# A change to a kernel

A Trainium2 kernel in raw Bass. Each change is traced through the code before it is run; then its result is given, and at the end why.

## The inputs

From the reference program:

~~~python
D_MODEL = 2048
BATCH = 1
SEQ = 256
DEPTH = 2
N_MEM = 256
W_MEM = D_MODEL // 4
W_CONV = (D_MODEL - W_MEM) // 2
W_DIFF = D_MODEL - W_MEM - W_CONV
W_MIX = W_CONV + W_DIFF + W_MEM
CONV_GROUP_DIM = 128
CONV_GROUPS = W_CONV // CONV_GROUP_DIM
CONV_WIDTH = 3
DIFF_V_DIM = 128
DIFF_HALF_DIM = 64
DIFF_HEADS = W_DIFF // DIFF_V_DIM
MEM_HEAD_DIM = 128
MEM_HEADS = W_MEM // MEM_HEAD_DIM
Q_BLOCK = 128
EPS = 1e-6
SPLIT_SIZES = (W_CONV, W_CONV, W_CONV, W_CONV,
               W_DIFF, W_DIFF, W_DIFF, W_DIFF,
               W_MEM, W_MEM)
IN_COLS = sum(SPLIT_SIZES)
DEPTH_2 = 1
HEAD_DIM_A = 64
HQ_A = 16
HKV_A = 4
GQA_GROUP = HQ_A // HKV_A
WINDOW = 128
ROPE_THETA = 10000.0
H_B = 4
DK_B = D_MODEL // 2 // H_B
DV_B = D_MODEL // H_B
GK_RANK = 16
GK_NORMALIZER = 16.0
CHUNK = 64
D_FF = ((8 * D_MODEL // 3 + 255) // 256) * 256
Q_A = HQ_A * HEAD_DIM_A
KV_A = HKV_A * HEAD_DIM_A
QK_B = H_B * DK_B
V_B = H_B * DV_B
IN_COLS_2 = sum(SPLIT_SIZES_2)
def setup_inputs(seed=0):
    out = dict(first_inputs(seed))
    for name, value in second_inputs(seed + 1).items():
        if name != "x":
            out[name + "_2"] = value
    return out
def setup_inputs(seed=0):
    import zlib
    import numpy as np
    out = dict(_drawn_inputs(seed))
    spreads = {}
    factors = {'conv_b': 5.091,
     'diff_q_norm_g': 6.739,
     'diff_k_norm_g': 6.667,
     'lambda_q1': 4.217,
     'lambda_q2': 2.691,
     'lambda_k2': 3.854,
     'diff_head_norm_g': 7.338,
     'mem_norm_g': 8.0,
     'mem_q_norm_g': 8.0,
     'mem_k_norm_g': 8.0,
     'mix_norm_pre_2': 6.053,
     'mix_norm_post_2': 44.014,
     'attn_sinks_2': 64.0,
     'b_gk_2': 5.108,
     'gla_norm_2': 42.31,
     'ffn_norm_pre_2': 36.432,
     'ffn_norm_post_2': 53.999,
     'conv_b_2': 36.984}
    for name, (base, spread) in spreads.items():
        noise = np.random.default_rng([zlib.crc32(name.encode()), seed]).standard_normal(out[name].shape)
        drawn = base * np.exp(spread * noise) if base else spread * noise
        out[name] = jnp.asarray(drawn.astype(out[name].dtype))
    for name, factor in factors.items():
        out[name] = (out[name] * factor).astype(out[name].dtype)
    return out
~~~

## The kernel

This version passes the check below. Parts that the changes do not touch are left out, as marked.

~~~python
from contextlib import ExitStack
import numpy as np
import concourse.bass as bass
from concourse import mybir
F32, F32R, I32 = mybir.dt.float32, mybir.dt.float32r, mybir.dt.int32
ALU, ACT = mybir.AluOpType, mybir.ActivationFunctionType
AX_X = mybir.AxisListType.X
P = 128
T = 256
D = 2048
KT = D // P
EPS = 1e-6
# ... lines 13 to 17 left out
RING = 4
# ... lines 19 to 21 left out
MOD_STEPS = [
    ("mem1", 6), ("qkv0", 20), ("out0", 16), ("qkv1", 20), ("out1", 12), ("q_a", 8), ("kv_a", 4),
# ... lines 24 to 30 left out
INPUTS = [
    "x", "mem", "norm_g", "w_in", "conv_w", "conv_b", "diff_q_norm_g", "diff_k_norm_g",
# ... lines 33 to 38 left out
PARAM_ROWS = {}
# ... lines 40 to 51 left out
PARAM_GROUPS = 7
GROUP_ROWS = [sum(r for g, _, r in PARAM_ROWS.values() if g == k) for k in range(PARAM_GROUPS)]
# ... lines 54 to 62 left out
GLA_HEADS, GLA_DV_T, GLA_DK_T, GK_RANK, GK_DIV = 4, 4, 2, 16, 16.0
# ... lines 64 to 67 left out
class Stage:
    def __init__(self, name, source, per_pair, pairs, body, inputs, kind, dst, tiles=2,
# ... lines 70 to 80 left out
        assert pairs % body == 0 and self.units % RING == 0
# ... lines 82 to 98 left out
def make_plan(d):
# ... lines 100 to 105 left out
    mem_in = []
    for l in range(DEPTH):
        mem_in.append(split_input())
        s.append(Stage(f"mem{l}", columns(d["w_mem_kv"][l], 0), 4, 4, 2, mem_in[l], "plain", MEM_KV,
                       rstd=0))
    x_in, y_in = [], []
    for l in range(DEPTH):
        x_in.append(split_input())
        w = d["w_in"][l]
        for name, first, pairs, beside, unit in (
                ("qkv", D_Q, 10, None, 0), ("heads_a", D_G + 2, 6, "diff", 0),
                ("heads_b", A_X, 6, "diff", 3), ("heads_c", A_C, 6, "mem", 0)):
            s.append(Stage(name.replace("_", str(l)) if beside else f"{name}{l}",
                           columns(w, P * first), 4, pairs, 2, x_in[l], "plain", first,
# ... lines 120 to 155 left out
    for stage in s:
        unit, pair = stage.place(unit, pair)
    by_name = {stage.name: stage for stage in s}
    for name, then, inside in (("mem0", "mem1", 4), ("mem1", "x0", 4), ("out0", "x1", 3),
# ... lines 160 to 164 left out
    for stage, following in zip(s, s[1:] + [None]):
        stage.next = following
    plan = Plan()
    place_modulation(plan, s, by_name)
    plan.stages, plan.s, plan.mem_in, plan.x_in, plan.y_in = s, by_name, mem_in, x_in, y_in
    plan.h2, plan.oa_in, plan.ob_in, plan.m_in, plan.f_in = h2, oa_in, ob_in, m_in, f_in
    return plan
def place_modulation(plan, stages, by_name):
    units = []
    for name, steps in MOD_STEPS:
        stage = by_name[name]
# ... lines 176 to 181 left out
    plan.mod_steps, plan.mod_sums, plan.mod_adds = {}, {}, {}
    for n, unit in enumerate(units):
        plan.mod_steps.setdefault(unit, []).append(n)
        if n % KT == KT - 1:
            total = unit + 2
            stage = next(stage for stage in stages if total < end_unit(stage))
            heads = stage.beside in ("diff", "mem", "win")
# ... lines 189 to 193 left out
    plan.loads, plan.unit_load, plan.step_load = [], {}, {}
# ... lines 195 to 198 left out
    for unit in range(RING):
        load_unit(unit)
    for unit in range(end_unit(stages[-1])):
        load_unit(unit + RING)
# ... lines 203 to 207 left out
class Chain:
    def __init__(self, engine, sem):
        self.engine, self.sem, self.done = engine, sem, 0
    def link(self, instruction):
        instruction.then_inc(self.sem, 1)
        self.done += 1
        self.engine.wait_ge(self.sem, self.done)
def wait_from_zero(engine, sem, value):
    if value > 0:
        engine.wait_ge(sem, value)
# ... lines 218 to 220 left out
def program_sync(sp, k):
    d = k.inputs
# ... lines 223 to 229 stand in the diff
        dst = k.ROWS[row:row + rows, group, :]
        if name in ("diff_q_norm_g", "diff_k_norm_g"):
            for half in range(2):
                sp.dma_start(dst[:, 64 * half:64 * half + 64],
                             d[name]).then_inc(k.rows_landed, 16)
# ... lines 235 to 239 left out
        elif len(source.shape) == 2:
            source = source.rearrange("a n -> (a n)")
# ... lines 242 to 247 stand in the diff
    by_unit = {}
    for stage in k.stages:
# ... lines 250 to 252 left out
    def load(r):
        if r >= RAWS:
            what, n = k.plan.loads[r - RAWS]
            sp.wait_ge(k.split_ready if what == "unit" else k.mod_used, n + 1)
        what, n = k.plan.loads[r]
        if what == "step":
            block, kt = n // KT, n % KT
            sp.dma_start(k.RAWMOD[:, r % RAWS, :],
# ... lines 261 to 264 left out
        stage, j, q = by_unit[n]
# ... lines 266 to 270 left out
        sp.dma_start(raw, stage.source(j, q)).then_inc(k.landed[r % RAWS], 16)
    s = k.plan.s
    for r in range(len(k.plan.loads)):
        if r == RING:
            load_tokens(d["x"], KT, k.x_landed)
        if r == k.plan.unit_load[s["out1"].unit0 + s["out1"].units]:
            sp.wait_ge(k.unit_out, units_of(2))
            sp.dma_start(k.SINKS[:, :], d["attn_sinks_2"].rearrange("a n -> (a n)")
                         .partition_broadcast(P)).then_inc(k.small_landed, 16)
            sp.dma_start(k.POSI[:, :], d["positions_2"]).then_inc(k.small_landed, 16)
        if r == k.plan.unit_load[s["q_b"].unit0]:
            sp.wait_ge(k.trig_ready, 1)
            sp.dma_start(k.WUP[:, :], d["w_gk_up_2"][0]).then_inc(k.wup_landed, 16)
        load(r)
    sp.wait_ge(k.out_ready, 2)
    sp.wait_ge(k.out_ready_dve, 2)
    sp.dma_start(k.out[0].rearrange("(r p) n -> p r n", p=P),
                 k.TOKENS[0][:, :, :]).then_inc(k.stored, 16)
    sp.wait_ge(k.stored, 16)
def pe_stage(pe, k, stage):
    operand = k.AH if stage.inputs is None else k.XH
    def turn(i, last):
        for b in range(stage.body):
            bank0 = 2 * ((stage.pair0 + b) % 2)
            wait_from_zero(pe, k.evacuated, i * stage.body + (stage.pair0 + b - 1))
            for q in range(stage.per_pair):
                w = b * stage.per_pair + q
                if stage.inputs is not None and b == 0:
                    need = q + 1 if stage.kind != "ffn" else 2 * (q % 2) + 2
                    pe.wait_ge(k.xh_ready, stage.inputs + need)
                if stage.inputs is None and b == 0:
                    pe.wait_ge(k.evacuated, stage.pair0 - UK * (stage.per_pair - q - 1))
                pe.wait_ge(k.split_ready, i * stage.units + (stage.unit0 + w + 1))
                for kc in range(UK):
                    for h in range(stage.tiles):
# ... lines 306 to 309 left out
                        bank, x = k.ACC[:, bank0 + s], operand[:, tile]
                        cols = slice(h * P, h * P + P)
                        pe.matmul(bank, k.WH[:, w % RING, kc, cols], x, start=tile == 0,
                                  stop=False)
                        mm = pe.matmul(bank[:, 0:T], k.WL[:, w % RING, kc, cols], x[:, 0:T],
                                       start=False, stop=tile == tiles - 1)
                mm.then_inc(k.unit_done, 1)
                if stage.unit0 + i * stage.units + w in k.plan.mod_sums:
# ... lines 318 to 330 stand in the diff
                    pe.wait_ge(k.mk_ready, 2)
                if stage.name == "out1" and (i, w) == (1, 7):
                    pe_rotary(pe, k)
                if stage.norm is not None and b % 2 == 1 and q == 1 and i * stage.body + b > 1:
                    presummed_sums(pe, k, stage.norm, (i * stage.body + b) // 2 - 1)
                if stage.sums_last is not None and w == 1 and i == 0:
                    chunk_sums(pe, k, stage.sums_last, 3)
    stage_turns(stage, turn)
    if stage.norm is not None and stage.norm != 2:
        chunk_sums(pe, k, stage.norm, 3)
def act_split(act, k, stage, i, w):
    slot, width = w % RING, P * stage.tiles
    unit = stage.unit0 + i * stage.units + w
    r = k.plan.unit_load[unit]
    act.wait_ge(k.landed[r % RAWS], 16 * (r // RAWS + 1))
    wait_from_zero(act, k.unit_done, unit - RING + 1)
    act.activation(k.WH[:, slot, :, 0:width], k.RAW[:, r % RAWS, :, 0:width],
                   ACT.Copy).then_inc(k.hi_ready, 1)
def dve_split(dve, k, stage, i, w):
    slot, width = w % RING, P * stage.tiles
    unit = stage.unit0 + i * stage.units + w
    dve.wait_ge(k.hi_ready, unit + 1)
    dve.tensor_tensor(k.WL[:, slot, :, 0:width],
# ... lines 354 to 363 stand in the diff
    elif stage.next is not None:
        split(engine, k, stage.next, 0, w + RING - stage.units)
def act_stage(act, k, stage, chain):
    def gate(i, b, q):
        f = i * stage.body + (stage.dst + b)
        bank = 2 * ((stage.pair0 + b) % 2)
        if q == 1:
            act.wait_ge(k.unit_done, i * stage.units + (stage.unit0 + b * stage.per_pair + 2))
            act.wait_ge(k.evacuated, i * stage.body + (stage.pair0 + b))
            act.activation(k.HIGH[:, 0, :], k.ACC[:, bank, T:2 * T],
                           ACT.Copy).then_inc(k.gate_high, 1)
# ... lines 375 to 377 left out
    def turn(i, last):
        for b in range(stage.body):
            for q in range(stage.per_pair):
                split_ahead(act, k, stage, i, b * stage.per_pair + q, last, act_split)
                act_beside(act, k, stage, i, b * stage.per_pair + q, chain)
                if stage.kind == "ffn":
                    gate(i, b, q)
                if stage.norm is not None and b % 2 == 0 and q == 2 and i * stage.body + b > 0:
# ... lines 386 to 401 stand in the diff
                    act_rotary(act, k)
                if last and b == stage.body - 1 and q < stage.inside and stage.then:
                    act_input_chunk(act, k, k.preps[stage.then], q)
# ... lines 405 to 408 left out
            act.activation(k.HIGH[:, first:stage.tiles],
                           k.ACC[:, bank + first:bank + stage.tiles, T:2 * T],
                           ACT.Copy).then_inc(k.high_ready, 1)
    stage_turns(stage, turn)
    if stage.then is not None:
        for c in range(stage.inside, k.preps[stage.then].chunks):
            act_input_chunk(act, k, k.preps[stage.then], c)
    if stage.norm is not None:
        act_squares(act, k, stage.norm, 3, end_pair(stage))
def dve_stage(dve, k, stage, chain):
    def evacuate(i, b):
        j = i * stage.body + b
        bank = 2 * ((stage.pair0 + b) % 2)
        low, high = k.ACC[:, bank:bank + stage.tiles, 0:T], k.HIGH[:, 0:stage.tiles]
        dve.wait_ge(k.high_ready, i * stage.body + (stage.pair0 + b + 1))
        if stage.rstd is not None:
# ... lines 425 to 436 left out
        elif stage.kind == "ffn":
            value(i, b, j, low, high)
# ... lines 439 to 460 left out
        chain.link(dve.scalar_tensor_tensor(out=cv, in0=u[:, 1:1 + T], scalar=column(taps[1]),
                                            in1=cv, op0=ALU.mult, op1=ALU.add))
        dve.scalar_tensor_tensor(out=cv, in0=u[:, 0:T], scalar=column(taps[0]), in1=cv,
                                 op0=ALU.mult, op1=ALU.add).then_inc(done, 1)
    def gate(i, b):
# ... lines 466 to 469 left out
        causal_conv(0, f, k.ACC[:, bank, 0:T], k.HIGH[:, 0, :], k.gate_conv)
    def value(i, b, j, low, high):
# ... lines 472 to 475 left out
        value = k.CV[:, 1, :]
        chain.link(dve.tensor_tensor(value, value, k.SG[:, :], ALU.mult))
        hi, lo = (k.AH[:, bass.ds(j, 1), s * T:s * T + T].rearrange("p a t -> p (a t)")
                  for s in range(2))
        chain.link(dve.tensor_scalar(hi, value, 1.0, None, ALU.mult))
        dve.tensor_tensor(lo, value, hi.bitcast(F32), ALU.subtract).then_inc(k.evacuated, 1)
    def turn(i, last):
        for b in range(stage.body):
            for q in range(stage.per_pair):
                w = b * stage.per_pair + q
                split_ahead(dve, k, stage, i, w, last, dve_split)
                if stage.kind == "ffn" and q == 2:
                    gate(i, b)
                if stage.norm is not None and b % 2 == 0 and q == 3 and i * stage.body + b > 0:
                    dve_presum(dve, k, stage.norm, (i * stage.body + b) // 2 - 1, chain)
                if w == 7:
                    dve_next_squares(dve, k, stage, i, last)
                unit = stage.unit0 + i * stage.units + w
# ... lines 494 to 501 stand in the diff
                    dve_rotary(dve, k)
                if stage.name == "out1" and (i, w) == (2, 2):
# ... lines 504 to 506 left out
                if last and b == stage.body - 1 and q < stage.inside and stage.then:
                    dve_input_chunk(dve, k, k.preps[stage.then], q)
            evacuate(i, b)
    stage_turns(stage, turn)
    if stage.then is not None:
        for c in range(stage.inside, k.preps[stage.then].chunks):
            dve_input_chunk(dve, k, k.preps[stage.then], c)
def squares_of(k, n, c):
    first = {1: 24, 6: 40}.get(n, SQUARES) + 4 * c
    return k.PR[:, first:first + 4, :]
def sums_of(k, n):
    return k.OU[:, 1, 0:T] if n in (1, 5) else k.SC[:, 0, 0:T]
def rstd_of(k, n):
    return (k.RSTDM if n == 0 else k.RSTD)[:, :]
def chunk_sums(pe, k, n, c):
    pe.wait_ge(k.squared, 4 * n + c + 1)
    for f in range(4):
        mm = pe.matmul(sums_of(k, n), k.ONES[:, :], squares_of(k, n, c)[:, f, :],
                       start=c + f == 0, stop=c + f == 6)
# ... lines 526 to 532 stand in the diff
    chain.link(dve.tensor_tensor(squares[:, 0:2, :], squares[:, 0:2, :], squares[:, 2:4, :],
                                 ALU.add))
    dve.tensor_tensor(squares[:, 0, :], squares[:, 0, :], squares[:, 1, :],
# ... lines 536 to 543 stand in the diff
    source = k.Y if n in (0, 4, 6) else k.X
    act.activation(squares_of(k, n, c), source[:, 4 * c:4 * c + 4, :],
                   ACT.Square).then_inc(k.squared, 1)
def act_rstd(act, k, n, chain):
    out = rstd_of(k, n)
    act.wait_ge(k.summed, n + 1)
    chain.link(act.activation(out, sums_of(k, n), ACT.Ln, scale=1.0 / D, bias=k.EPS[:, 0:1]))
# ... lines 551 to 557 stand in the diff
def act_input_chunk(act, k, prep, c):
    input_waits(act, k, prep, c)
    if prep.scaled is not None:
        act.wait_ge(k.scaled, 4 * prep.scaled + c + 1)
    if prep.gain is None:
        f = 4 * c
        for first, count in prep.chunk(c):
            last = act.activation(k.XH[:, f:f + count, 0:T], k.PR[:, first:first + count, :],
                                  ACT.Copy)
            f += count
        last.then_inc(k.hi_input, 1)
        return
    for f in range(4 * c, 4 * c + 4):
        if prep.shift is None:
            last = act.activation(k.XH[:, f, 0:T], prep.source(k)[:, f, :], ACT.Copy,
                                  scale=prep.gain(k)[:, f:f + 1])
        else:
            last = act.activation(k.XH[:, f, 0:T], k.PR[:, SCALED + f, :], ACT.Identity,
                                  bias=prep.shift(k)[:, f:f + 1])
    last.then_inc(k.hi_input, 1)
# ... lines 578 to 584 left out
def dve_input_chunk(dve, k, prep, c):
    dve.wait_ge(k.hi_input, prep.first + c + 1)
    if prep.gain is None:
        f = 4 * c
        for first, count in prep.chunk(c):
            last = dve.tensor_tensor(k.XH[:, f:f + count, T:2 * T],
                                     k.PR[:, first:first + count, :],
                                     k.XH[:, f:f + count, 0:T].bitcast(F32), ALU.subtract)
            f += count
        last.then_inc(k.xh_ready, 1)
        return
    for f in range(4 * c, 4 * c + 4):
        hi = k.XH[:, f, 0:T].bitcast(F32)
        if prep.shift is None:
            last = dve.scalar_tensor_tensor(out=k.XH[:, f, T:2 * T], in0=prep.source(k)[:, f, :],
                                            scalar=prep.gain(k)[:, f:f + 1], in1=hi,
                                            op0=ALU.mult, op1=ALU.subtract)
        else:
            last = dve.scalar_tensor_tensor(out=k.XH[:, f, T:2 * T], in0=k.PR[:, SCALED + f, :],
                                            scalar=prep.shift(k)[:, f:f + 1], in1=hi,
                                            op0=ALU.add, op1=ALU.subtract)
    last.then_inc(k.xh_ready, 1)
def act_input(act, k, prep):
    for c in range(prep.chunks):
        act_input_chunk(act, k, prep, c)
def dve_input(dve, k, prep):
    if prep.scaled is not None:
        dve_scale_chunk(dve, k, prep, 0)
    for c in range(prep.chunks):
        if prep.scaled is not None and c + 1 < prep.chunks:
            dve_scale_chunk(dve, k, prep, c + 1)
        dve_input_chunk(dve, k, prep, c)
# ... lines 617 to 621 left out
def make_preps(plan):
# ... lines 623 to 626 left out
    def prep(first, free, ready=None, chunks=4, norm=None, scaled=None, source=None, gain=None,
             shift=None, chunk=None):
        return Prep(first, plan.s[free] if free else None, chunks, norm, scaled, source, gain,
                    shift, chunk, ready)
# ... lines 631 to 633 left out
        return lambda c: [(first + 4 * c, 4)]
    def mixed(c):
# ... lines 636 to 645 stand in the diff
        "y1": prep(plan.y_in[1], "heads1c", lambda k, c: [(k.branches_ready, min(c, 1) + 3)],
                   chunk=mixed),
# ... lines 648 to 658 left out
def scores_operands(k, kind, c, b, m):
    rows = slice(0, P) if kind == "mem" else slice(64 * c, 64 * c + 64)
    q = k.QN[rows, c if kind == "mem" else 0, P * b:P * b + P]
    keys = k.MK[:, 4 * m.layer + 2 * m.unit + c, :] if kind == "mem" else k.KN[rows, 0, :]
    return q, keys
def pe_scores(pe, k, kind, u, m=None):
    pe.wait_ge(k.qk_ready, u + 1)
    if kind == "mem":
        pe.wait_ge(k.mk_ready, m.layer + 1)
    for c in range(2):
        for b in range(2):
            q, keys = scores_operands(k, kind, c, b, m)
            mm = pe.matmul(k.SC[:, c, b * T:b * T + T], q, keys, start=True, stop=True)
    mm.then_inc(k.scores_ready, 1)
def pe_turn_probs(pe, k, kind, u):
    pe.wait_ge(k.probs_ready, u + 1)
    wait_from_zero(pe, k.unit_out, u)
    for c in range(1 if kind == "diff" else 2):
        for kc in range(2):
            for b in range(2):
                first = kc * T + b * P
                mm = pe.transpose(k.SC[:, c, first:first + P],
                                  k.PROB[:, 2 * c + b, kc * P:kc * P + P], k.IDENT[:, :])
    if kind != "mem":
        for kc in range(2):
            mm = pe.transpose(k.OU[:, 1, kc * P:kc * P + P], k.VS[:, kc * P:kc * P + P],
                              k.IDENT[:, :])
    mm.then_inc(k.turned, 1)
def pe_values(pe, k, kind, u, m=None):
    pe.wait_ge(k.turns_copied, u + 1)
    for c in range(1 if kind == "diff" else 2):
        for kc in range(2):
            if kind == "mem":
# ... lines 692 to 698 left out
            mm = pe.matmul(out, v, k.TURNED[:, c, kc * T:kc * T + T], start=kc == 0, stop=kc == 1)
    mm.then_inc(k.pv_ready, 1)
def pe_unit_norm(pe, k, kind, u):
    pe.wait_ge(k.qk_squared, u + 1)
    wait_from_zero(pe, k.turns_copied, u)
    pe.matmul(k.SC[:, 0, :], (k.HALVES if kind == "diff" else k.ONES)[:, :], k.SQ[:, :, :],
# ... lines 705 to 711 left out
def act_exps(act, k, kind, u, sinks=None):
    scale = {"diff": DIFF_SCALE, "mem": MEM_SCALE, "win": WIN_SCALE}[kind]
    act.wait_ge(k.maxed, u + 1)
    for g in range(4):
        source = k.SC[:, g // 2, (g % 2) * T:(g % 2) * T + T] if kind == "mem" else k.PROB[:, g, :]
# ... lines 717 to 723 left out
def act_copy_turned(act, k, kind, u):
    act.wait_ge(k.turned, u + 1)
    if kind == "diff":
        act.activation(k.TURNED[:, 0, :], k.SC[:, 0, :], ACT.Copy)
    else:
        last = act.activation(k.TURNED[:, :, :], k.SC[:, :, :], ACT.Copy)
    if kind != "mem":
        last = act.activation(k.VT[:, :], k.OU[:, 1, 0:T], ACT.Copy)
    last.then_inc(k.turns_copied, 1)
def dve_maxima(dve, k, kind, u, chain, head=None):
    scale = {"diff": DIFF_SCALE, "mem": MEM_SCALE, "win": WIN_SCALE}[kind]
    dve.wait_ge(k.scores_ready, u + 1)
    if kind == "mem":
# ... lines 737 to 751 left out
def dve_probs(dve, k, kind, u, chain, layer=0):
# ... lines 753 to 772 left out
def unit_beside(stage, i):
    if stage.beside == "diff":
        return i + (units_of(stage.layer) + stage.first)
    if stage.beside == "mem":
# ... lines 777 to 780 left out
def pe_beside(pe, k, stage, i, w):
# ... lines 782 to 784 left out
    if u is None:
# ... lines 786 to 799 left out
    elif w == 7 and kind == "diff":
        pe.wait_ge(k.o_squared, i + (DIFF_T * stage.layer + stage.first + 1))
        pe.matmul(k.OU[:, 1, 0:T], k.ONES[:, :], k.TURNED[:, 1, 0:T], start=True,
                  stop=True).then_inc(k.o_summed, 1)
def act_beside(act, k, stage, i, w, chain):
    if stage.beside == "gla":
        act_linear_step(act, k, stage.first + i, w, chain)
    if stage.beside == "mem" and i == MEM_T // 2:
        act_mix_step(act, k, stage, w)
    u, kind = unit_beside(stage, i), stage.beside
    if u is None:
# ... lines 811 to 813 left out
    elif w == 4 and kind == "mem" and i == 0:
# ... lines 815 to 822 left out
    elif w == 6 and kind == "mem" and i == 1:
# ... lines 824 to 834 left out
def dve_beside(dve, k, stage, i, w, chain):
    if stage.beside == "gla":
        dve_linear_step(dve, k, stage.first + i, w, chain)
    if stage.beside == "mem" and i == MEM_T // 2:
        dve_mix_step(dve, k, stage.layer, w, chain)
    u, kind, l = unit_beside(stage, i), stage.beside, stage.layer
    if u is None:
# ... lines 842 to 849 left out
        dve_maxima(dve, k, kind, u, chain, head=head)
    elif w == 3 + late:
        dve_probs(dve, k, kind, u, chain, layer=l)
# ... lines 853 to 859 left out
def pe_memory_keys(pe, k, l):
    pe.wait_ge(k.mk_squared, l + 1)
    pe.wait_ge(k.rstd_ready, 2)
    for c in range(2):
        pe.matmul(k.SC[:, c, :], k.ONES[:, :], k.MKSQ[:, 2 * c:2 * c + 2, :], start=True, stop=True)
    for h in range(MEM_T):
        for kc in range(2):
            mm = pe.transpose(k.OU[:, kc, h * P:h * P + P],
                              k.PR[:, MEM_KV + MEM_T + h, kc * P:kc * P + P], k.IDENT[:, :])
    mm.then_inc(k.mk_summed, 1)
def act_memory_keys(act, k, l, chain):
    act.wait_ge(k.mk_summed, l + 1)
    chain.link(act.activation(k.MKRS[:, :, :], k.SC[:, :, :], ACT.Ln, scale=1.0 / P,
                              bias=k.EPS[:, 0:1]))
    act.activation(k.MV[:, l, :, :], k.OU[:, :, :], ACT.Copy)
    act.activation(k.MKRS[:, :, :], k.MKRS[:, :, :], ACT.Exp,
                   scale=-0.5).then_inc(k.mk_rstd, 1)
def dve_key_squares(dve, k, l):
    keys = k.PR[:, MEM_KV:MEM_KV + MEM_T, :]
    dve.wait_ge(k.evacuated, end_pair(k.plan.s[f"mem{l}"]))
    dve.tensor_tensor(k.MKSQ[:, :, :], keys, keys, ALU.mult).then_inc(k.mk_squared, 1)
def dve_memory_keys(dve, k, l):
    keys = k.PR[:, MEM_KV:MEM_KV + MEM_T, :]
    dve.wait_ge(k.mk_rstd, l + 1)
    for h in range(MEM_T):
        last = dve.scalar_tensor_tensor(
            out=k.MK[:, MEM_T * l + h, :], in0=keys[:, h, :], scalar=k.param("mem_k_norm_g", l),
            in1=k.MKRS[:, h // 2, (h % 2) * T:(h % 2) * T + T], op0=ALU.mult, op1=ALU.mult)
    last.then_inc(k.mk_ready, 1)
    dve.wait_ge(k.mk_ready, l + 1)
# ... lines 890 to 980 left out
def dve_outputs(dve, k, kind, n, u, l):
# ... lines 982 to 986 left out
    else:
        dve.wait_ge(k.pv_ready, u + 1)
        if kind == "mem":
# ... lines 990 to 1021 left out
def pe_decays(pe, k):
# ... lines 1023 to 1025 left out
    for t in range(GLA_T):
        mm = pe.matmul(gates_psum(k, t), k.WUP[:, t * P:t * P + P], k.GKL[0:GK_RANK, :],
                       start=True, stop=True)
    mm.then_inc(k.decay_logits, 1)
def pe_linear_step(pe, k, h, w):
    if w == 5:
        pe.wait_ge(k.gla_ready, h + 1)
        for e in range(GLA_DV_T):
            for tb in range(2):
                mm = pe.transpose(k.OU[:, tb, e * P:e * P + P],
                                  k.PR[:, V_B + 4 * h + e, tb * P:tb * P + P], k.IDENT[:, :])
# ... lines 1037 to 1040 left out
        for c, first in ((0, 0), (1, 3), (2, None)):
            later = 3 - c
            for d in range(2):
                q = (k.QIN[:, d, 3 * CHUNK:] if first is None else
                     k.QFAR[:, d, first * CHUNK:(first + later) * CHUNK])
                mm = pe.matmul(gla_scores(k, c, c + 1, later),
                               k.KEND[:, d, c * CHUNK:c * CHUNK + CHUNK], q, start=d == 0,
                               stop=d == 1)
        mm.then_inc(k.gla_turned, 1)
    elif w == 8:
        pe.wait_ge(k.gla_copied, h + 1)
        pe.wait_ge(k.gla_masked, h + 1)
        for e in range(GLA_DV_T):
            out = k.OU[:, e // 2, (e % 2) * T:(e % 2) * T + T]
            pe.matmul(out, k.VTOK[:, 0, e * P:e * P + P], k.AT[:, 0:T], start=True, stop=False)
            mm = pe.matmul(out[:, P:T], k.VTOK[:, 1, e * P:e * P + P], k.AT[:, T:T + P],
                           start=False, stop=True)
        mm.then_inc(k.gla_out, 1)
    elif w == 11:
        pe.wait_ge(k.gla_presummed, h + 1)
        pe.matmul(k.SC[:, 0, 0:T], k.ONES[:, :], k.OSQ[:, 0, :], start=True,
# ... lines 1062 to 1065 left out
def act_decays(act, k, chain):
# ... lines 1067 to 1072 left out
    act.activation(k.GTMP[:, :, :], k.GTMP[:, :, :], ACT.Ln,
                   bias=k.ONES[:, 0:1]).then_inc(k.softplus_ready, 1)
def act_linear_step(act, k, h, w, chain):
# ... lines 1076 to 1086 left out
    elif w == 5:
        act.wait_ge(k.gla_turned, h + 1)
        act.activation(k.VTOK[:, :, :], k.OU[:, :, :], ACT.Copy).then_inc(k.gla_copied, 1)
# ... lines 1090 to 1165 left out
def act_gate(act, k, name, first, function, sem):
    act.wait_ge(k.evacuated, end_pair(k.plan.s[name]))
    for c in range(4):
        tiles = k.PR[:, first + 4 * c:first + 4 * c + 4, :]
        act.activation(tiles, tiles, function).then_inc(sem, 1)
# ... lines 1171 to 1177 left out
def dve_post_norm(dve, k, n, derived, chain):
    dve.wait_ge(k.rstd_ready, n + 1)
    for c in range(4):
# ... lines 1181 to 1185 left out
        tiles = slice(4 * c, 4 * c + 4)
        dve.tensor_tensor(k.X[:, tiles, :], k.X[:, tiles, :], k.Y[:, tiles, :],
# ... lines 1188 to 1205 stand in the diff
    for f in range(4):
        for b in range(2):
            source = k.TOKENS[r // 4][:, b, (4 * (r % 4) + f) * P:(4 * (r % 4) + f + 1) * P]
            first = (f % 2) * T + b * P
            mm = pe.transpose(target[:, f // 2, first:first + P], source, k.IDENT[:, :])
    mm.then_inc(k.turned_in, 1)
# ... lines 1212 to 1226 stand in the diff
def act_copy_in(act, k, r):
# ... lines 1228 to 1234 stand in the diff
    act.wait_ge(k.lambda_sums, 1)
    act.activation(k.LAME[:, :], k.LAMS[:, :], ACT.Exp).then_inc(k.small_act, 1)
def dve_start(dve, k, chain):
    dve.memset(k.EPS[:, :], EPS).then_inc(k.eps_ready, 1)
    for h in range(DIFF_T):
# ... lines 1240 to 1252 stand in the diff
                                 op0=ALU.subtract, op1=ALU.subtract)
        last = dve.tensor_scalar(k.HEADG[:, l:l + 1], k.param("diff_head_norm_g", l),
# ... lines 1255 to 1269 left out
def pe_modulation(pe, k, block, stage, head):
# ... lines 1271 to 1274 left out
    for c in range(MOD_COLS // P):
        mm = pe.matmul(modulation_sums(k)[:, c:c + 1], k.MODACC[:, c * P:c * P + P],
                       k.ONES[:, 0:1], start=True, stop=True)
    mm.then_inc(k.mod_sum, 1)
def modulation_sums(k):
    return k.OU[:, 1, 2 * T - MOD_COLS // P:2 * T]
def dve_modulation_sums(dve, k, block, chain):
# ... lines 1282 to 1289 left out
    if part is None:
# ... lines 1291 to 1296 left out
        chain.link(dve.scalar_tensor_tensor(out=k.DERIVED[:, n, :], in0=mods, scalar=1.0,
                                            in1=k.params(gain, KT), op0=ALU.add, op1=ALU.mult))
    else:
        chain.link(dve.tensor_tensor(k.DERIVED[:, n, :], mods, k.params(gain, KT), ALU.mult))
def program_gpsimd(pool, k):
    chain = Chain(pool, k.pool_step)
    def select(out, pattern, base, channel, fill, keep):
        chain.link(pool.affine_select(out=out, in_=out, pattern=pattern, base=base,
                                      channel_multiplier=channel, compare_op=keep, fill=fill))
    pool.memset(k.ROWS[:, :, :], 0.0).then_inc(k.rows_cleared, 1)
    pool.memset(k.HALVES[:, :], 1.0)
    chain.link(pool.memset(k.IDENT[:, :], 0.0))
    select(k.IDENT[:, :], [[-1, P]], 0, 1, 1.0, ALU.not_equal)
# ... lines 1310 to 1314 left out
    pool.memset(k.ONES[:, :], 1.0).then_inc(k.consts_ready, 1)
# ... lines 1316 to 1318 left out
        chain.link(pool.affine_select(out=out, in_=out, pattern=pattern, base=base,
                                      channel_multiplier=channel, compare_op=keep, fill=fill))
# ... lines 1321 to 1380 left out
def pe_end(pe, k):
    for r in range(4):
# ... lines 1383 to 1386 left out
        for f in range(4):
            for b in range(2):
                mm = pe.transpose(target[:, b, f * P:f * P + P],
                                  k.X[:, 4 * r + f, b * P:b * P + P], k.IDENT[:, :])
        mm.then_inc(k.turned_out, 1)
def copy_out(engine, k, r, copy, sem):
    target = k.SC if r % 2 == 0 else k.OU
    engine.wait_ge(k.turned_out, r + 1)
    copy(k.TOKENS[0][:, :, 4 * P * r:4 * P * (r + 1)], target[:, :, :]).then_inc(sem, 1)
FIRST_BLOCK = ("qkv{}", "heads{}a", "heads{}b", "heads{}c")
SECOND_BLOCK = ("q_a", "kv_a", "q_b", "k_b", "v_b0", "v_b1", "gk")
def program_tensor(pe, k):
# ... lines 1399 to 1407 stand in the diff
            pe_stage(pe, k, s[name.format(l)])
        pe_stage(pe, k, s[f"out{l}"])
# ... lines 1410 to 1414 left out
    for c in range(4):
        chunk_sums(pe, k, 5, c)
# ... lines 1417 to 1419 left out
def program_scalar(act, k):
    s, p = k.plan.s, k.preps
    chain = Chain(act, k.act_step)
    def products(name):
        act_stage(act, k, s[name], chain)
# ... lines 1425 to 1439 stand in the diff
            products(name.format(l))
        act_mix_end(act, k, l)
# ... lines 1442 to 1446 left out
    act_input(act, k, p["h2"])
# ... lines 1448 to 1465 left out
    act_input(act, k, p["f"])
# ... lines 1467 to 1471 left out
    for r in (0, 2):
        copy_out(act, k, r, lambda out, in_: act.activation(out, in_, ACT.Copy), k.out_ready)
def program_vector(dve, k):
    s, p = k.plan.s, k.preps
    chain = Chain(dve, k.dve_step)
# ... lines 1477 to 1488 stand in the diff
        for name in FIRST_BLOCK:
            products(name.format(l))
        dve_mix_end(dve, k, l)
        products(f"out{l}")
    dve_input(dve, k, p["h2"])
# ... lines 1494 to 1506 left out
    dve_input(dve, k, p["f"])
# ... lines 1508 to 1512 left out
        copy_out(dve, k, r, dve.tensor_copy, k.out_ready_dve)
ROW_LOADS = len(PARAM_ROWS) + 2
def make_semaphores(nc, k, ctx):
    def semaphore(name):
        return ctx.enter_context(nc.semaphore(name))
    k.memory_landed = semaphore("memory_landed")
    k.x_landed = semaphore("x_landed")
    k.rows_cleared = semaphore("rows_cleared")
    k.rows_landed = semaphore("rows_landed")
    k.lambda_landed = semaphore("lambda_landed")
# ... lines 1523 to 1534 left out
    k.summed = semaphore("summed")
# ... lines 1536 to 1589 left out
    k.gb_ready = semaphore("gb_ready")
    k.gated = semaphore("gated")
# ... lines 1592 to 1597 stand in the diff
    k.small_act = semaphore("small_act")
    k.lambda_sums = semaphore("lambda_sums")
# ... lines 1600 to 1612 left out
def place_buffers(nc, k, ctx):
# ... lines 1614 to 1630 left out
    k.WH = Region(16 * size).put("WH", [P, RING, UK, 2 * P], F32R)
    k.WL = Region(16 * size).put("WL", [P, RING, UK, 2 * P], F32R)
# ... lines 1633 to 1635 left out
    k.TOKENS0 = pr.put("TOKENS0", [P, 2, D])
# ... lines 1637 to 1639 left out
    k.ROWS = pr.put("ROWS", [P, PARAM_GROUPS, P], tile=48)
    k.LV = pr.put("LV", [P, DEPTH, 4, 64], tile=52)
    k.LP = pr.put("LP", [P, DEPTH * 2, 64], tile=54)
    k.TOKENS = [k.TOKENS0, k.TOKENS1]
# ... lines 1644 to 1695 left out
    k.PARAM = Region(4 * PARAM_GROUPS * P).put("PARAM", [P, PARAM_GROUPS * P])
    def small(name, shape):
        return Region((int(np.prod(shape[1:])) * 4 + 31) // 32 * 32).put(name, shape)
    k.IDENT = small("IDENT", [P, P])
    k.ONES = small("ONES", [P, P])
# ... lines 1701 to 1718 left out
    k.ACC = ctx.enter_context(nc.psum_tensor("ACC", [P, 4, 2 * T], F32))
    k.SC = ctx.enter_context(nc.psum_tensor("SC", [P, 2, 2 * T], F32))
    k.OU = ctx.enter_context(nc.psum_tensor("OU", [P, 2, 2 * T], F32))
def build(nc, *tensors):
# ... lines 1723 to 1725 left out
    k.plan = make_plan(k.inputs)
    k.stages, k.preps = k.plan.stages, make_preps(k.plan)
    with ExitStack() as ctx:
# ... lines 1729 to 1737 left out
        def _(sp):
            program_sync(sp, k)
# ... lines 1740 to 1765 left out
~~~

## The check

Each version is built for the chip and then run in the instruction-level simulator with its race detector on. The run must end, and the outputs must be finite and agree with the reference within bounds. A version can fail by a data race, a semaphore race, a deadlock, NaN or inf, wrong values, a read of memory that it has not written, or a refusal by the build. The simulator fills memory that was never written with NaN and refuses most reads of bytes that still belong to an earlier tile.

## Change 1, to the kernel above

~~~diff
--- before.py
+++ after.py
@@ -223,7 +223,12 @@
     def load_tokens(source, where, landed):
         sp.dma_start(k.PR[:, where:where + KT, :].rearrange("p (r f) t -> p r (f t)", r=2),
                      source[0].rearrange("(r p) n -> p r n", p=P)).then_inc(landed, 16)
-    load_tokens(d["mem"], 0, k.memory_landed)
+    def load_memory(r):
+        cols = slice(4 * P * r, 4 * P * (r + 1))
+        sp.dma_start(k.TOKENS0[:, :, cols], d["mem"][0].rearrange("(r p) n -> p r n", p=P)[:, :, cols]
+                     ).then_inc(k.memory_landed, 16)
+    load_memory(0)
+    load_memory(1)
     sp.wait_ge(k.rows_cleared, 1)
     loads = 0
     for name, (group, row, rows) in PARAM_ROWS.items():
@@ -242,6 +247,8 @@
         sp.dma_start(dst, source.rearrange("(r n) -> r n", n=P)).then_inc(k.rows_landed, 16)
         loads += 1
     assert loads == ROW_LOADS
+    load_memory(2)
+    load_memory(3)
     for v, name in enumerate(("lambda_q1", "lambda_k1", "lambda_q2", "lambda_k2")):
         sp.dma_start(k.LV[:, :, v, :], d[name].partition_broadcast(P)).then_inc(
             k.lambda_landed, 16)
@@ -318,13 +325,17 @@
                     pe_modulation(pe, k, k.plan.mod_sums[stage.unit0 + i * stage.units + w], stage,
                                   stage.first + i + 1)
                 pe_beside(pe, k, stage, i, w)
-                if stage.name == "mem0" and (i, w) == (0, 1):
-                    pe.wait_ge(k.copied_act, 3)
+                if stage.name == "mem0" and (i, w) == (0, 3):
                     for c in range(4):
-                        chunk_sums(pe, k, 0, c)
-                if stage.name == "mem0" and i == 0 and w in (2, 4):
-                    pe_turn_tokens(pe, k, w + 2)
-                    pe_turn_tokens(pe, k, w + 3)
+                        presummed_sums(pe, k, 0, c)
+                if stage.name == "mem0" and i == 0 and w in (4, 6):
+                    pe_turn_tokens(pe, k, w)
+                    pe_turn_tokens(pe, k, w + 1)
+                if stage.name == "mem0" and (i, w) == (1, 5):
+                    for c in range(4):
+                        presummed_sums(pe, k, 1, c)
+                if stage.name == "mem1" and (i, w) == (0, 0):
+                    pe_memory_keys(pe, k, 0)
                 if stage.name == "qkv0" and (i, w) == (0, 5):
                     pe_memory_keys(pe, k, 1)
                 if stage.name == "qkv0" and (i, w) == (0, 7):
@@ -354,10 +365,6 @@
                       k.RAW[:, k.plan.unit_load[unit] % RAWS, :, 0:width],
                       k.WH[:, slot, :, 0:width].bitcast(F32),
                       ALU.subtract).then_inc(k.split_ready, 1)
-def split_ring(engine, k, stage, split):
-    if stage is not None:
-        for w in range(RING):
-            split(engine, k, stage, 0, w)
 def split_ahead(engine, k, stage, i, w, last, split):
     if not last or w + RING < stage.units:
         split(engine, k, stage, i, w + RING)
@@ -386,16 +393,18 @@
                     act_squares(act, k, stage.norm, (i * stage.body + b) // 2 - 1,
                                 stage.pair0 + i * stage.body + b)
                 w = b * stage.per_pair + q
-                if stage.name == "mem0" and (i, w) == (0, 1):
+                if stage.name == "mem0" and (i, w) == (0, 3):
                     act_rstd(act, k, 0, chain)
-                if stage.name == "mem0" and i == 0 and w in (2, 4):
-                    act_copy_in(act, k, w + 2)
-                if stage.name == "mem0" and (i, w) == (0, 3):
+                if stage.name == "mem0" and i == 0 and w in (4, 6):
+                    act_copy_in(act, k, w // 2 * 2)
+                if stage.name == "mem0" and (i, w) == (0, 5):
                     act_small(act, k)
-                if stage.name == "mem0" and i == 0 and w in (6, 7):
-                    act.wait_ge(k.copied_dve, w - 3)
-                    for c in (2 * w - 12, 2 * w - 11):
+                if stage.name == "mem0" and i == 1 and w in (0, 1):
+                    act.wait_ge(k.copied_dve, w + 3)
+                    for c in (2 * w, 2 * w + 1):
                         act_squares(act, k, 1, c)
+                if stage.name == "mem1" and (i, w) == (0, 0):
+                    act_memory_keys(act, k, 0, chain)
                 if stage.name == "qkv0" and (i, w) == (0, 5):
                     act_memory_keys(act, k, 1, chain)
                 if stage.name == "out1" and (i, w) == (2, 5):
@@ -494,8 +503,13 @@
                 if unit in k.plan.mod_adds:
                     dve_modulation_sums(dve, k, k.plan.mod_adds[unit], chain)
                 dve_beside(dve, k, stage, i, w, chain)
-                if stage.name == "mem0" and i == 0 and w in (3, 5):
-                    copy_in(dve, k, w + 2, dve.tensor_copy, k.copied_dve)
+                if stage.name == "mem0" and i == 0 and w in (5, 7):
+                    copy_in(dve, k, w, dve.tensor_copy, k.copied_dve)
+                if stage.name == "mem0" and (i == 0 and w in (1, 2) or i == 1 and w in (2, 3)):
+                    for c in (2 * (w - i) - 2, 2 * (w - i) - 1):
+                        dve_presum(dve, k, i, c, chain)
+                if stage.name == "mem1" and (i, w) == (0, 1):
+                    dve_memory_keys(dve, k, 0)
                 if stage.name == "qkv0" and (i, w) == (0, 6):
                     dve_memory_keys(dve, k, 1)
                 if stage.name == "out1" and (i, w) == (1, 5):
@@ -526,7 +540,7 @@
     if c == 3:
         mm.then_inc(k.summed, 1)
 def presummed_count(n, c):
-    return 3 * (2, 3, 4, 6).index(n) + c + 1
+    return {0: 0, 1: 4, 2: 8, 3: 11, 4: 14, 6: 17}[n] + c + 1
 def dve_presum(dve, k, n, c, chain):
     squares = squares_of(k, n, c)
     dve.wait_ge(k.squared, 4 * n + c + 1)
@@ -536,8 +550,10 @@
                       ALU.add).then_inc(k.presummed, 1)
 def presummed_sums(pe, k, n, c):
     pe.wait_ge(k.presummed, presummed_count(n, c))
-    pe.matmul(sums_of(k, n), k.ONES[:, :], squares_of(k, n, c)[:, 0, :], start=c == 0,
-              stop=False)
+    mm = pe.matmul(sums_of(k, n), k.ONES[:, :], squares_of(k, n, c)[:, 0, :], start=c == 0,
+                   stop=c == 3)
+    if c == 3:
+        mm.then_inc(k.summed, 1)
 def act_squares(act, k, n, c, pairs=None):
     if pairs is not None:
         act.wait_ge(k.evacuated, pairs)
@@ -551,7 +567,7 @@
     act.activation(out, out, ACT.Exp, scale=-0.5).then_inc(k.rstd_ready, 1)
 def input_waits(engine, k, prep, c):
     for sem, value in prep.ready(k, c) if prep.ready else ():
-        engine.wait_ge(sem, value)
+        wait_from_zero(engine, sem, value)
     if prep.free is not None:
         early = prep.free.per_pair - c - 1 if c < prep.free.inside else 0
         engine.wait_ge(k.unit_done, end_unit(prep.free) - early)
@@ -636,10 +652,11 @@
         return ([(A_X, 4)], [(A_X + 4, 2), (D_Q, 2)], [(D_Q + 2, 4)], [(M_Q, 4)])[c]
     x, y = (lambda k: k.X), (lambda k: k.Y)
     return {
-        "mem0": prep(plan.mem_in[0], None, lambda k, c: [(k.copied_act, 3), (k.copied_dve, 2)],
+        "mem0": prep(plan.mem_in[0], None, lambda k, c: [(k.params_ready, 1), (k.copied_act, c // 2 + 1),
+                                                (k.copied_dve, (c + 1) // 2)],
                      source=y, gain=param("mem_norm_g", 0)),
         "mem1": prep(plan.mem_in[1], "mem0", source=y, gain=param("mem_norm_g", 1)),
-        "x0": prep(plan.x_in[0], "mem1", lambda k, c: [(k.copied_act, 5), (k.copied_dve, 4)],
+        "x0": prep(plan.x_in[0], "mem1", lambda k, c: [(k.copied_act, 4), (k.copied_dve, 4)],
                    source=x, gain=param("norm_g", 0)),
         "y0": prep(plan.y_in[0], "heads0c", lambda k, c: [(k.branches_ready, min(c, 1) + 1)], chunk=mixed),
         "x1": prep(plan.x_in[1], "out0", pairs_of("out0"), source=x, gain=param("norm_g", 1)),
@@ -1188,18 +1205,19 @@
                           ALU.add).then_inc(k.x_updated, 1)
 def pe_start(pe, k):
     pe.wait_ge(k.consts_ready, 1)
-    pe.wait_ge(k.rows_landed, 16 * ROW_LOADS)
-    for g in range(PARAM_GROUPS):
-        mm = pe.transpose(k.ACC[:, g // 4, (g % 4) * P:(g % 4) * P + P], k.ROWS[:, g, :],
-                          k.IDENT[:, :])
-    mm.then_inc(k.turned_in, 1)
-    pe.wait_ge(k.memory_landed, 16)
     for r in range(4):
+        pe.wait_ge(k.memory_landed, 16 * (r + 1))
         pe_turn_tokens(pe, k, r)
+        if r == 1:
+            pe.wait_ge(k.rows_landed, 16 * ROW_LOADS)
+            for g in range(PARAM_GROUPS):
+                mm = pe.transpose(k.ACC[:, g // 4, (g % 4) * P:(g % 4) * P + P], k.ROWS[:, g, :],
+                                  k.IDENT[:, :])
+            mm.then_inc(k.turned_params, 1)
 def pe_turn_tokens(pe, k, r):
     target = k.SC if r % 2 == 0 else k.OU
     if r >= 2:
-        pe.wait_ge(k.copied_act if r % 2 == 0 else k.copied_dve, r // 2 + (r % 2 == 0))
+        pe.wait_ge(k.copied_act if r % 2 == 0 else k.copied_dve, r // 2)
     if r == 4:
         pe.wait_ge(k.x_landed, 16)
         pe.wait_ge(k.rstd_ready, 1)
@@ -1212,15 +1230,16 @@
 def copy_in(engine, k, r, copy, sem):
     target = k.SC if r % 2 == 0 else k.OU
     dst = (k.Y, k.X)[r // 4][:, 4 * (r % 4):4 * (r % 4) + 4, :]
-    engine.wait_ge(k.turned_in, r + 2)
+    engine.wait_ge(k.turned_in, r + 1)
     copy(dst, target[:, :, :].rearrange("p a (b t) -> p (a b) t", b=2)).then_inc(sem, 1)
 def act_start(act, k):
-    act.wait_ge(k.turned_in, 1)
+    act_copy_in(act, k, 0)
+    act.wait_ge(k.turned_params, 1)
     act.activation(k.PARAM[:, 0:4 * P], k.ACC[:, 0, :], ACT.Copy)
     act.activation(k.PARAM[:, 4 * P:PARAM_GROUPS * P],
-                   k.ACC[:, 1, 0:(PARAM_GROUPS - 4) * P], ACT.Copy).then_inc(k.copied_act, 1)
-    for r in (0, 2):
-        act_copy_in(act, k, r)
+                   k.ACC[:, 1, 0:(PARAM_GROUPS - 4) * P], ACT.Copy).then_inc(k.params_ready, 1)
+    act_copy_in(act, k, 2)
+def act_distances(act, k):
     act.wait_ge(k.dist_raw, 1)
     act.activation(k.DIST[:, :, :], k.DISTI[:, :, :], ACT.Abs).then_inc(k.small_act, 1)
     act.wait_ge(k.small_act, 1)
@@ -1228,7 +1247,7 @@
     copy_in(act, k, r, lambda out, in_: act.activation(out, in_, ACT.Copy), k.copied_act)
 def act_small(act, k):
     group, row, rows = PARAM_ROWS["c_2"]
-    act.wait_ge(k.copied_act, 1)
+    act.wait_ge(k.params_ready, 1)
     act.activation(k.CACT[:, :], k.PARAM[:, P * group + row:P * group + row + rows],
                    ACT.Silu).then_inc(k.c_ready, 1)
     act.preload_act_table_set("natural_log_exp_and_others")
@@ -1240,13 +1259,14 @@
         dve.memset(k.NEGS[:, h:h + 1], -SLOPES[h] / DIFF_SCALE)
     for r in (1, 3):
         copy_in(dve, k, r, dve.tensor_copy, k.copied_dve)
+def dve_lambdas(dve, k, chain):
     dve.wait_ge(k.lambda_landed, 64)
     lv = k.LV[:, :, :, :].rearrange("p l (a b) n -> p (l a) b n", b=2)
     chain.link(dve.tensor_tensor(k.LP[:, :, :], lv[:, :, 0, :], lv[:, :, 1, :], ALU.mult))
     dve.tensor_reduce(k.LAMS[:, :], k.LP[:, :, :], AX_X, ALU.add).then_inc(k.lambda_sums, 1)
 def dve_small(dve, k, chain):
     dve.wait_ge(k.small_act, 2)
-    dve.wait_ge(k.copied_act, 1)
+    dve.wait_ge(k.params_ready, 1)
     for l in range(DEPTH):
         dve.scalar_tensor_tensor(out=k.NEGLAM[:, l:l + 1], in0=k.LAME[:, 2 * l + 1:2 * l + 2],
                                  scalar=LAM_INIT[l], in1=k.LAME[:, 2 * l:2 * l + 1],
@@ -1399,9 +1419,6 @@
     s, p = k.plan.s, k.preps
     pe_start(pe, k)
     pe_stage(pe, k, s["mem0"])
-    for c in range(4):
-        chunk_sums(pe, k, 1, c)
-    pe_memory_keys(pe, k, 0)
     pe_stage(pe, k, s["mem1"])
     for l in range(DEPTH):
         for name in FIRST_BLOCK:
@@ -1425,15 +1442,16 @@
     def tables():
         act.preload_act_table_set("natural_log_exp_and_others")
     act_start(act, k)
-    split_ring(act, k, s["mem0"], act_split)
+    for w in range(RING):
+        act_split(act, k, s["mem0"], 0, w)
+        act_input_chunk(act, k, p["mem0"], w)
+    act_distances(act, k)
     tables()
     act.wait_ge(k.eps_ready, 1)
-    act_input(act, k, p["mem0"])
     for c in range(4):
         act_squares(act, k, 0, c)
     products("mem0")
     act_rstd(act, k, 1, chain)
-    act_memory_keys(act, k, 0, chain)
     products("mem1")
     for l in range(DEPTH):
         for name in FIRST_BLOCK:
@@ -1477,12 +1495,13 @@
     def products(name):
         dve_stage(dve, k, s[name], chain)
     dve_start(dve, k, chain)
-    split_ring(dve, k, s["mem0"], dve_split)
-    dve_input(dve, k, p["mem0"])
+    for w in range(RING):
+        dve_split(dve, k, s["mem0"], 0, w)
+        dve_input_chunk(dve, k, p["mem0"], w)
+    dve_lambdas(dve, k, chain)
     products("mem0")
     dve_small(dve, k, chain)
     dve_key_squares(dve, k, 0)
-    dve_memory_keys(dve, k, 0)
     products("mem1")
     dve_key_squares(dve, k, 1)
     for l in range(DEPTH):
@@ -1592,6 +1611,8 @@
     k.x_updated = semaphore("x_updated")
     k.consts_ready = semaphore("consts_ready")
     k.turned_in = semaphore("turned_in")
+    k.turned_params = semaphore("turned_params")
+    k.params_ready = semaphore("params_ready")
     k.copied_act = semaphore("copied_act")
     k.copied_dve = semaphore("copied_dve")
     k.dist_raw = semaphore("dist_raw")
~~~

### Trace

1. Hunks, in order.
- `load_tokens(d["mem"], 0, ...)` becomes four `load_memory(r)` DMAs into column slices of TOKENS0. Each adds 16 to `memory_landed`; two come before the row loads and two after.
- `pe_stage`: n=0 sums move to mem0 (0,3) and become presummed. x turns move to w=4 and 6, n=1 sums to (1,5), memory keys 0 to mem1 (0,0).
- `split_ring` is removed.
- `act_stage`: rstd 0 moves to w=3, copies to w=4 and 6, small to w=5, n=1 squares to i=1 w=0 and 1, memory keys to mem1 (0,0).
- `dve_stage`: copies move to w=5 and 7, new presums for n=0 and 1, memory keys at mem1 (0,1).
- `presummed_count`, `presummed_sums` and `input_waits` are recounted.
- Preps mem0 and x0 get new counts.
- `pe_start`: per-chunk memory waits, parameters turned after r=1 on `turned_params`.
- `copy_in` waits `r + 1`; `act_start`, `act_small` and `dve_small` use `params_ready`; `act_distances` and `dve_lambdas` are split off.
- The programs interleave split and input chunk. There are two new semaphores.

2. Counts of `copied_act`, `copied_dve`, `turned_in`. Parameters no longer increment them. Act copies r=0,2,4,6 give 1 to 4; DVE copies r=1,3,5,7 give 1 to 4. `pe_turn_tokens` waits `r // 2`: r=2 needs act 1, r=4 act 2, r=6 act 3; r=3, 5, 7 need DVE 1, 2, 3. Each is the previous copy out of the same target, SC or OU. `copy_in` waits r+1 turns. x0 waits 4 and 4, which covers all of X.

3. mem0 input chunks. Chunk c reads Y tiles written by r=c. Waits are c=0: act 1, DVE 0; c=1: 1, 1; c=2: 2, 1; c=3: 2, 2. All correct, and the zero goes through `wait_from_zero`. The gain needs PARAM, covered by `(k.params_ready, 1)`. Does the first matmul into ACC bank 0 overtake the PARAM evacuation? PE waits `xh_ready`, DVE waits `hi_input`, Act waits `params_ready`: closed.

4. Start-up progress. PE turns r=0 and 1, then waits for the rows; SP reaches memory loads 2 and 3 after the rows, needing only Pool's `rows_cleared`. Act copies r=0, waits for parameters, copies r=2. DVE copies r=1, then r=3. Act split 0 needs only its weight load; chunk 0, then chunk 1, need only those copies and the parameters. No cycle.

5. n=0 sums. Act squares all four chunks before mem0. DVE presums c=0,1 at w=1 and c=2,3 at w=2, reaching `presummed` 4. PE after unit 3 runs four matmuls into SC bank 0; r=2 in SC has been copied, since input chunk 2 waited `copied_act` 2 before the squares. Then `summed` is 1, and Act at w=3 produces rstd. PE r=4 waits `rstd_ready` 1 before overwriting SC. DVE evacuates pair 0 after w=3 and has no earlier block. Closed.

6. x turns. After unit 4 PE turns 4 and 5; Act copies 4 at w=4, DVE copies 5 at w=5. After unit 6 PE turns 6 and 7, needing act 3 and DVE 3, both already issued. DVE copies 7 at w=7. No wait points backwards.

7. n=1 squares go to PR tiles 24 to 39, and tiles 24 to 31 hold the second half of the x tokens. Can c=0,1 overwrite tokens still being turned by r=7? At i=1 w=0 Act first splits unit 12, waiting `unit_done` 9, that is unit 8 done. Turn 7 stands before unit 7 on PE, and matmuls complete in program order. Closed. The X reads wait `copied_dve` 3 then 4; the wait for 4 also covers Act's own r=6 copy, since DVE's split of unit 11 waits `hi_ready` 12, which Act raises after that copy, before DVE's r=7 copy.

8. n=1 sums. DVE at i=1 w=2 gives c=0,1 and w=3 gives c=2,3: `presummed` 5 to 8, matching base 4. PE at (1,5) writes OU bank 1, last read by DVE's r=7 copy. Act waited `copied_dve` 4 at w=1 before its split of unit 14 at w=2; DVE's split there waits that `hi_ready`, then presums, so PE is ordered after the copy. Later bases 8, 11, 14, 17 step by 3 because c=3 of those norms uses `chunk_sums`.

9. Memory keys 0 inside mem1. PE waits `mk_squared` 1 and `rstd_ready` 2; DVE does `dve_key_squares` before mem1, Act does rstd 1 before mem1. Does mem1 overwrite the keys in MEM_KV too early? DVE evacuates pair 0 after w=3, while `dve_memory_keys` runs at w=1 and waits `mk_ready`; its `mk_rstd` wait follows PE's transposes. Closed. `dve_small` needs `small_act` 2: distances precede mem0 and the exponent is at w=5. Its lambda input is issued by DVE before mem0.

10. `memory_landed`. SP issues `load_memory(0)` and `load_memory(1)` back to back with no wait between, both `.then_inc(k.memory_landed, 16)`. PE waits `16 * (r + 1)`: first 16, then turns r=0 from columns 0 to 511. Which increments can make that 16? Each DMA runs on up to 16 engines, each posting +1 separately. With load 0 at 15 engines and load 1 at 1 engine the semaphore reads 16, while part of load 0 has not landed. The Trainium skill's DMA page (Bandwidth & Descriptors) says this of two in-flight DMAs sharing a semaphore: a wait for 16·(k+1) can pass early, and issue order on one queue does not order completion.

11. Can anything close that? Between loads 0 and 1 there is no SP wait. `wait_ge(k.rows_cleared, 1)` concerns Pool only. Loads 2 and 3 are likewise adjacent, so the wait for 48 can be met by increments of load 3. Before the change one DMA fed this semaphore and the wait was for its total. Other shared uses in view, `rows_landed` at `16 * ROW_LOADS` and `lambda_landed` at 64, wait for the full sum; the RAW ring has one semaphore per slot. The partial waits are new and unclosed.

12. Operands. The TOKENS0 slices are [P, 2, 512] on both sides and lie inside the tensor; the presum operands are the same as for other norms. No illegal access appears.

13. Ranking. Counts, banks and progress close. The remaining fault is the partial wait on `memory_landed`, met at PE's first token turn: a wait that increments of different unordered DMAs can satisfy. A stale read of TOKENS0 would be its consequence. A semaphore race is forecast; the doubt is whether the detector treats DMAs of one queue as ordered.

Verdict before the run: it fails with a semaphore race (chance of passing: 22 in 100).

### Result

The version failed with a semaphore race.

~~~text
SemaphoreRace: PE (I-11822) waits for semaphore $100 memory_landed >= 16, which can be met by SP (I-135) (incremented it to 16) and also by SP (I-136) (incremented it to 32): on hardware the wait may pass after either.
~~~

## Trying a fix

Steps 10 and 11 of the trace found this: SP (I-135) and SP (I-136) are adjacent memory loads raising $100 memory_landed to 16 and 32, and PE (I-11822) waits for 16. Each chunk needs its own count of 16; separate semaphores supply that and keep all four loads in flight.

~~~diff
--- before.py
+++ after.py
@@ -227,5 +227,5 @@
         cols = slice(4 * P * r, 4 * P * (r + 1))
         sp.dma_start(k.TOKENS0[:, :, cols], d["mem"][0].rearrange("(r p) n -> p r n", p=P)[:, :, cols]
-                     ).then_inc(k.memory_landed, 16)
+                     ).then_inc(k.memory_landed[r], 16)
     load_memory(0)
     load_memory(1)
@@ -1207,5 +1207,5 @@
     pe.wait_ge(k.consts_ready, 1)
     for r in range(4):
-        pe.wait_ge(k.memory_landed, 16 * (r + 1))
+        pe.wait_ge(k.memory_landed[r], 16)
         pe_turn_tokens(pe, k, r)
         if r == 1:
@@ -1535,5 +1535,5 @@
     def semaphore(name):
         return ctx.enter_context(nc.semaphore(name))
-    k.memory_landed = semaphore("memory_landed")
+    k.memory_landed = [semaphore(f"memory_landed{r}") for r in range(4)]
     k.x_landed = semaphore("x_landed")
     k.rows_cleared = semaphore("rows_cleared")
~~~

Each PE wait now counts the whole increment of exactly one DMA, so no other load can satisfy it. rows_landed and lambda_landed are waited on only at their full totals. The patch adds three semaphores, likely within the 256 on the core, of which some are reserved. The larger doubt is a fault hidden behind the first: Act now reads DISTI after writing XH, and the buffer placement is left out. The traced counts and bank order hold, so a pass is more likely. Chance of passing: 76 in 100.

The patched version passed the check.

The run confirms that separate semaphores cure the race: only load r can meet the wait for `memory_landed[r]`. All four loads can still be in flight, so no overlap and no part of the change is given up. No other printed line needs the same mend. The doubt over DISTI and XH rested on left-out placement, and the check reported nothing there. The patched version was not run on a chip.

## Why change 1 failed

The deciding rule is in the Trainium skill's DMA page: a DMA's increment is up to 16 independent posts by its engines, so with two DMAs in flight on one semaphore, a wait for part of the total can pass before the earlier one has landed. Before the change a single DMA fed `memory_landed`, and PE waited for its whole 16.

A run on a chip could go wrong: `pe_turn_tokens` could read TOKENS0 columns that had not landed, giving wrong tokens.

The trace in hindsight. The forecast was right, and by the right cause; steps 10 and 11 decided it and hold. Recounted against the code, the `r // 2` copy waits, the chunk waits (1,0), (1,1), (2,1), (2,2), the presum bases 0, 4, 8, 11, 14, 17 and the split of unit 12 waiting `unit_done` 9 agree. Step 7's unit 12 takes mem0 to start at unit 0, though the lines of `place` are left out. The result settles the doubt in step 13: for this partial wait the checker does not take the increments of these two DMAs of one SP queue on `memory_landed` as ordered. The patched version passes with the other changes kept, in line with the places that steps 2 to 9 closed.

To carry over. When one DMA is split into several that share a completion semaphore, check every wait for less than the full total. Each DMA that such a wait does not count must be ordered after the wait, or after the completion of the DMAs that it counts; otherwise it can help to meet the wait too early. Where that order is not wanted, give the DMAs semaphores of their own.
